# A change to a kernel

A Trainium2 kernel in raw Bass. Each change is traced through the code before it is run; then its result is given, and at the end why.

## The inputs

From the reference program:

~~~python
D_MODEL = 1024
BATCH = 1
SEQ = 1024
DEPTH = 1
GRID_W = 64
CTX_LEN = 256
HEAD_DIM = 64
N_Q_HEADS = 12
N_KV_HEADS = 4
Q_PER_KV = N_Q_HEADS // N_KV_HEADS
ATTN_WIDTH = N_Q_HEADS * HEAD_DIM
KV_WIDTH = N_KV_HEADS * HEAD_DIM
N_FOURIER_GROUPS = 4
FOURIER_GROUP_DIM = 64
FOURIER_WIDTH = N_FOURIER_GROUPS * FOURIER_GROUP_DIM
MIX_WIDTH = FOURIER_WIDTH + ATTN_WIDTH
IN_WIDTH = FOURIER_WIDTH + ATTN_WIDTH + 2 * KV_WIDTH
Q_BLOCK = 128
ROPE_BASE = 10000.0
N_EXPERTS = 16
EC_CAPACITY_FACTOR = 2
D_EXPERT = 2048
N_MOD = 6
NORM_EPS = 1e-6
kernel_name = "hymba_fnet_gqa_ec_moe_dit"
_drawn_inputs = setup_inputs
def setup_inputs(seed: int = 0) -> dict:
    key = jax.random.key(seed)
    ks = jax.random.split(key, 20)
    f32 = jnp.float32
    nrm = lambda k, shp, s: jax.random.normal(k, shp, f32) * s
    return {
        "x": nrm(ks[0], (BATCH, SEQ, D_MODEL), 1.0),
        "c": nrm(ks[1], (BATCH, D_MODEL), 1.0),
        "ctx": nrm(ks[2], (BATCH, CTX_LEN, D_MODEL), 1.0),
        "c_ctx": nrm(ks[3], (D_MODEL,), 1.0),
        "w_mod": nrm(ks[4], (DEPTH, D_MODEL, N_MOD * D_MODEL), 0.5 * D_MODEL ** -0.5),
        "b_mod": nrm(ks[5], (DEPTH, N_MOD * D_MODEL), 0.02),
        "norm_mix_g": 1.0 + nrm(ks[6], (DEPTH, D_MODEL), 0.1),
        "norm_ffn_g": 1.0 + nrm(ks[7], (DEPTH, D_MODEL), 0.1),
        "w_in": nrm(ks[8], (DEPTH, D_MODEL, IN_WIDTH), D_MODEL ** -0.5),
        "w_four": nrm(ks[9], (DEPTH, N_FOURIER_GROUPS, FOURIER_GROUP_DIM, FOURIER_GROUP_DIM), FOURIER_GROUP_DIM ** -0.5),
        "q_norm_g": 1.0 + nrm(ks[10], (DEPTH, HEAD_DIM), 0.1),
        "k_norm_g": 1.0 + nrm(ks[11], (DEPTH, HEAD_DIM), 0.1),
        "w_out": nrm(ks[12], (DEPTH, MIX_WIDTH, D_MODEL), MIX_WIDTH ** -0.5),
        "w_router": nrm(ks[13], (DEPTH, D_MODEL, N_EXPERTS), D_MODEL ** -0.5),
        "w_gate": nrm(ks[14], (DEPTH, N_EXPERTS, D_MODEL, D_EXPERT), D_MODEL ** -0.5),
        "w_up": nrm(ks[15], (DEPTH, N_EXPERTS, D_MODEL, D_EXPERT), D_MODEL ** -0.5),
        "w_down": nrm(ks[16], (DEPTH, N_EXPERTS, D_EXPERT, D_MODEL), D_EXPERT ** -0.5),
        "final_norm_g": 1.0 + nrm(ks[17], (D_MODEL,), 0.1),
    }
def setup_inputs(seed=0):
    import zlib
    import numpy as np
    out = dict(_drawn_inputs(seed))
    spreads = {}
    factors = {'ctx': 8.0,
     'c_ctx': 3.504,
     'b_mod': 4.156,
     'norm_mix_g': 4.409,
     'norm_ffn_g': 3.05,
     'q_norm_g': 8.0,
     'k_norm_g': 8.0}
    for name, (base, spread) in spreads.items():
        noise = np.random.default_rng([zlib.crc32(name.encode()), seed]).standard_normal(out[name].shape)
        drawn = base * np.exp(spread * noise) if base else spread * noise
        out[name] = __import__('jax').numpy.asarray(drawn.astype(out[name].dtype))
    for name, factor in factors.items():
        out[name] = (out[name] * factor).astype(out[name].dtype)
    return out
~~~

## The kernel

This version passes the check below. Parts that the changes do not touch are left out, as marked.

~~~python
from contextlib import ExitStack
import numpy as np
import concourse.bass as bass
from concourse import mybir
P = 128
D = 1024
N = 1024
L = 256
HD = 64
NQ, NKV = 12, 4
REP = NQ // NKV
FG, FD = 4, 64
# ... lines 13 to 17 left out
E = 16
# ... lines 19 to 23 left out
KD = D // P
TL, TC = N // P, L // P
TS = TL + TC
KEYS = N + L
HALF = N // 2 + 1
UC = 512
UM = 256
SCALE = HD ** -0.5 * HD
# ... lines 32 to 36 left out
AX = mybir.AxisListType.X
INPUTS = ["x", "c", "ctx", "c_ctx", "w_mod", "b_mod", "norm_mix_g", "norm_ffn_g", "w_in", "w_four",
          "q_norm_g", "k_norm_g", "w_out", "w_router", "w_gate", "w_up", "w_down", "final_norm_g"]
def constants():
# ... lines 41 to 44 left out
    scale = 1 / np.sqrt(N * FD)
# ... lines 46 to 56 left out
def build(nc, a, out):
# ... lines 58 to 60 left out
    def sem(name):
        return ctx.enter_context(nc.semaphore(name))
# ... lines 63 to 68 left out
    w_in = a["w_in"][0].rearrange("(k p) n -> p k n", p=P)
# ... lines 70 to 74 left out
    q_d = dram("q_scratch", [TL, P, NQ * 2 * P], F32)
    h2_d = dram("h2_scratch", [N, D], F32)
    acc_d = dram("acc_scratch", [N, D], F32)
    with ctx:
        psum = ctx.enter_context(nc.psum_tensor("banks", [P, 8, 512], F32))
        ident = sb("ident", [P, P])
        ones = sb("ones", [P, P])
# ... lines 82 to 116 left out
        s = {n: sem(n) for n in (
# ... lines 118 to 122 left out
        unit_in = [sem(f"unit_in{i}") for i in range(2)]
        row_in = [sem(f"row_in{i}") for i in range(8)]
# ... lines 125 to 140 left out
        def after(eng, sem_, v):
            if not (isinstance(v, int) and v <= 0):
                eng.wait_ge(sem_, v)
        XT, PJ, QT = 0, 2, 5
# ... lines 145 to 147 left out
        with nc.Block() as block:
            @block.sync
            def _(sp):
# ... lines 151 to 159 left out
                for c in (2, 1, 0):
                    sp.dma_start(win[:, :, c * 512:(c + 1) * 512], w_in[:, :, c * 512:(c + 1) * 512]).then_inc(s["win_in"], 16)
# ... lines 162 to 167 left out
                def prep(n, par, kind):
                    if isinstance(n, int) and n == 0:
                        return
                    src = ctx_d[n] if kind == "ctx" else x_d[n - TC]
                    sp.wait_ge(s["xn_done"], n)
                    sp.dma_start(xt[:, :], src).then_inc(s["x_in"], 16)
# ... lines 174 to 196 left out
            def _(pool):
                pool.memset(ident[:, :], 0.0).then_inc(s["pool_order"], 1)
# ... lines 199 to 205 left out
                pool.memset(ss[:, 3, :], EPS * HD).then_inc(s["eps_done"], 1)
                pool.wait_ge(s["eps_done"], 1)
                def prep(n, par, kind):
                    pool.wait_ge(s["ss_done"], n + 1)
                    after(pool, s["xn_done"], n)
                    pool.tensor_tensor(stat[:, 1:2], stat[:, 0:1], eps_c[:, 1:2], ALU.add).then_inc(s["mean_done"], 1)
                    pool.wait_ge(s["mean_done"], n + 1)
                    pool.tensor_tensor(stat[:, 2:3], stat[:, 1:2], eps_c[:, 0:1], ALU.pow).then_inc(s["rstd_done"], 1)
                def norm(n, par, kind):
# ... lines 215 to 218 left out
                    pool.tensor_tensor(sq[:, c0:QK], prj[:, FW + c0:FW + QK], prj[:, FW + c0:FW + QK], ALU.mult).then_inc(s["pool_qk"], 1)
                    pool.tensor_copy(vs[:, n, :, 0, :], prj[:, FW + QK:IN].rearrange("p (h d) -> p h d", d=HD)).then_inc(s["pool_v"], 1)
# ... lines 221 to 224 left out
                    pool.tensor_tensor(ss[:, 1, h0:NH], ss[:, 0, h0:NH], ss[:, 3, h0:NH], ALU.add).then_inc(s["eps_done"], 1)
# ... lines 226 to 229 left out
            def _(act):
# ... lines 231 to 233 left out
                for u in range(NC_UNITS):
                    act.wait_ge(s["unit_used"], u + 1)
                    act.activation(c_rows[:, u * UM:(u + 1) * UM], psum[0:2, u % 2, 0:UM], ACT.Copy).then_inc(s["c_row_done"], 1)
                def prep(n, par, kind):
                    act.wait_ge(s["x_in"], 16 * (n + 1))
                    after(act, s["rstd_done"], n)
                    act.activation(junk[:, :], xt[:, :], ACT.Square, accum_out=stat[:, 0:1]).then_inc(s["ss_done"], 1)
                def turn(n, par, kind):
# ... lines 242 to 246 left out
                    for k in range(KD // 2):
                        i = act.activation(ht[par][:, k, :], psum[:, XT, k * P:(k + 1) * P], ACT.Identity,
                                           scale=mod_col[:, 0, j, k:k + 1], bias=mod_col[:, 1, j, k:k + 1])
                    i.then_inc(s["hTa"], 1)
                def two(n, par, kind):
# ... lines 252 to 258 left out
                    act.activation(prj[:, c0:IN], pj[:, c0:IN], ACT.Copy).then_inc(s["prj_done"], 1)
                def three(n, par, kind):
                    base = (n - TC) * QTG + TC
                    if kind == "ctx":
                        act.wait_ge(s["qkt_done"], n + 1)
                        act.activation(ks[:, 0:2, bass.ds(n * P, P)],
                                       psum[:, QT, 0:2 * P].rearrange("p (h n) -> p h n", n=P), ACT.Copy).then_inc(s["qkt_act"], 4)
                        return
                    act.wait_ge(s["q_out"], (n - TC + 1) * 16)
                    for j in range(0, QTG, 2):
                        act.wait_ge(s["qkt_done"], base + j + 1)
                        src = psum[:, QT, :].rearrange("p (h n) -> p h n", n=P)
                        dst = ks[:, :, bass.ds(n * P, P)] if j == 0 else \
                            qst[:, 2 * (j - 1):2 * j, :, :].rearrange("p h a n -> p (h a) n")
                        act.activation(dst, src, ACT.Copy).then_inc(s["qkt_act"], 1)
                pipeline(act, ((three, -2), (turn, 1), (prep, 2), (two, 0)))
            @block.vector
            def _(dve):
                order = [0]
                def link(ins):
                    order[0] += 1
                    ins.then_inc(s["dve_order"], 1)
# ... lines 281 to 293 left out
                CH = {"lat": 5, "ctx": 2}
                def prep(n, par, kind):
                    dve.wait_ge(s["rstd_done"], n + 1)
                    after(dve, s["xT_done"], 2 * n)
                    dve.tensor_scalar(xn[:, :], xt[:, :], stat[:, 2:3], ROOT, ALU.mult, ALU.mult).then_inc(s["xn_done"], 1)
# ... lines 299 to 306 left out
                def norm(n, par, kind):
# ... lines 308 to 310 left out
                    if isinstance(n, int) and n == TS - 2:
                        dve.wait_ge(s["xn_done"], TS)
                        dve.tensor_copy(c_wide, c_sig[:, :, 0:1].broadcast_to([P, KD, P])).then_inc(s["wide_done"], 1)
# ... lines 314 to 321 left out
                    def chain(ins):
                        count[0] += 1
                        ins.then_inc(s["dve_order"], 1)
                        dve.wait_ge(s["dve_order"], base + count[0])
# ... lines 326 to 333 left out
                    dve.tensor_tensor(hv(qkn[:, QW:QK]), hv(prj[:, FW + QW:FW + QK]),
                                      g_qk[:, 1, :].unsqueeze(1).broadcast_to([P, NKV, HD]), ALU.mult).then_inc(s["v_done"], 1)
                    dve.wait_ge(s["pool_qk"], n + 1)
                    dve.tensor_reduce(ss[:, 0, h0:NH], hv(sq[:, c0:QK]), AX, ALU.add).then_inc(s["ss16_done"], 1)
# ... lines 338 to 341 left out
                    if kind == "lat":
# ... lines 343 to 345 left out
                        for half in range(2):
                            tab = rope[:, 1, t, :].rearrange("p (g s d) -> p g s d", g=2, s=2)[:, :, half, :]
                            i = dve.tensor_tensor(r5[:, :, :, half, :], q5[:, :, :, 1 - half, :],
                                                  tab.unsqueeze(1).broadcast_to([P, NH, 2, HD // 4]), ALU.mult)
                        chain(i)
                        chain(dve.tensor_tensor(hv(qkn[:, :]), hv(qkn[:, :]),
                                                rope[:, 0, t, :].unsqueeze(1).broadcast_to([P, NH, HD]), ALU.mult))
                        chain(dve.tensor_tensor(rot[:, :], rot[:, :], qkn[:, :], ALU.add))
# ... lines 354 to 358 left out
                    if kind == "lat":
                        vq = hv(v[:, 0:QW]).unsqueeze(2).broadcast_to([P, NQ, 2, HD])
                        dve.tensor_copy(hlq[:, :, 0, :, :], vq)
                    chain(dve.tensor_copy(hlk[:, :, 0, :], hv(v[:, QW:QK])))
                    if kind == "lat":
                        dve.tensor_tensor(hlq[:, :, 1, :, :], vq, hlq[:, :, 0, :, :].bitcast(F32), ALU.subtract)
                    dve.tensor_tensor(hlk[:, :, 1, :], hv(v[:, QW:QK]), hlk[:, :, 0, :].bitcast(F32), ALU.subtract).then_inc(s["hl_done"], 1)
                    assert count[0] == CH[kind]
                def three(n, par, kind):
# ... lines 368 to 380 left out
                end = first_order + TC * CH["ctx"] + TL * CH["lat"]
                order[0] = end
                for u in range(NR_UNITS):
                    r = rows[:, u * UM // D, u * UM % D:u * UM % D + UM]
                    dve.wait_ge(s["row_mm"], u + 1)
                    i = dve.tensor_tensor(r, psum[:, ROW_BANKS[u % 6], 0:UM], r, ALU.add).then_inc(s["row_done"], 1)
                dve.wait_ge(s["row_done"], NR_UNITS)
                dve.scalar_tensor_tensor(out=rows[:, SC2, :], in0=rows[:, SC2, :], scalar=1.0, in1=xn[:, :],
                                         op0=ALU.add, op1=ALU.mult).then_inc(s["row_done"], 1)
                dve.wait_ge(s["row_done"], NR_UNITS + 1)
                dve.tensor_scalar(rows[:, SC2, :], rows[:, SC2, :], ROOT, None, ALU.mult)
            @block.tensor
            def _(pe):
                pe.wait_ge(s["ident_done"], 1)
                pe.wait_ge(s["small_in"], 16 * 4)
                pe.transpose(psum[:, 6, 0:5 * KD], vec[:, :], ident[0:5 * KD, 0:5 * KD]).then_inc(s["vec_t"], 1)
# ... lines 397 to 406 left out
                for b in range(2 * KD):
                    i = pe.transpose(psum[:, 7, 2 * b:2 * b + 2], c_rows[:, b * P:(b + 1) * P], ident[0:2, 0:2])
                i.then_inc(s["c_col_done"], 1)
                def turn(n, par, kind):
# ... lines 411 to 413 left out
                    for k in range(KD):
                        i = pe.transpose(psum[:, XT + k // 4, (k % 4) * P:(k % 4 + 1) * P], xn[:, k * P:(k + 1) * P], ident[:, :])
                        if k % 4 == 3:
                            i.then_inc(s["xT_done"], 1)
                def two(n, par, kind):
                    pe.wait_ge(s["hTa"], n + 1)
                    pe.wait_ge(s["hTb"], n + 1)
                    if isinstance(n, int) and n in (0, TC):
                        pe.wait_ge(s["win_in"], 16 if n == 0 else 48)
                    after(pe, s["prj_done"], n)
                    for c in ((1, 0, 2) if kind == "lat" else (2,)):
                        for k in range(KD):
                            i = pe.matmul(psum[:, PJ + c, :], ht[par][:, k, :], win[:, k, c * 512:(c + 1) * 512],
# ... lines 427 to 442 left out
                def three(n, par, kind):
                    if isinstance(n, int) and n == TS - 1:
# ... lines 445 to 449 left out
                    for j in range(QTG if kind == "lat" else 1):
# ... lines 451 to 457 left out
                        for b in range(4):
                            if j == 0:
                                src = k32[:, b * P:(b + 1) * P]
                            else:
                                src = q32[:, (4 * (j - 1) + b) * P:(4 * (j - 1) + b + 1) * P]
                            bank, col = (QT + b // 2, b % 2) if kind == "ctx" else (QT + j % 2, b)
                            i = pe.transpose(psum[:, bank, col * P:(col + 1) * P], src, ident[:, :])
# ... lines 465 to 469 left out
        nc_phase_b(nc, ctx, sem, sb, a, K, psum, ident, ones, rows, aff, eps_c, ks, vs, f_tok, y_t,
                   q_d, h2_d, acc_d, x_d)
        K.close()
        nc_phase_m(nc, ctx, sem, sb, a, psum, ident, rows, aff, eps_c, h2_d, acc_d, w_gate, w_up, w_down, out_d)
def after(eng, sem_, v):
    if not (isinstance(v, int) and v <= 0):
        eng.wait_ge(sem_, v)
def nc_phase_b(nc, ctx, sem, sb, a, K, psum, ident, ones, rows, aff, eps_c, ks, vs, f_tok, y_t,
               q_d, h2_d, acc_d, x_d):
# ... lines 479 to 485 left out
    s = {n: sem("f_" + n) for n in ("wf_zero", "chan_in", "dft_in", "ab_mm", "ab_done", "g_mm", "g_done", "y_mm", "y_done")}
    with nc.Block() as block:
# ... lines 488 to 512 left out
        def _(act):
            for c in range(2):
                for i in range(2):
                    act.wait_ge(s["g_mm"], 2 * c + i + 1)
                    act.activation(gt[:, c, i, 0:HALF - 1], psum[:, 2 * c + i, :], ACT.Copy).then_inc(s["g_done"], 1)
            for c in range(2):
                act.wait_ge(s["y_mm"], 3 * c + 1)
                act.activation(y_t[:, c, 0:HALF - 1], psum[:, 2 * c, :], ACT.Copy).then_inc(s["y_done"], 1)
        @block.tensor
        def _(pe):
# ... lines 523 to 535 left out
                                      start=(t == 0), stop=(t == TL - 1))
                    m.then_inc(s["g_mm"], 1)
            pe.wait_ge(s["ab_done"], 2)
            pe.wait_ge(s["g_done"], 5)
            for c in range(2):
                for (bank, lo, hi, b) in ((2 * c, 0, 512, 1), (2 * c + 1, 1, 512, 2), (7, 512, 513, 1)):
                    o = psum[:, bank, 0:hi - lo] if bank < 7 else psum[:, 7, c:c + 1]
                    pe.matmul(o, ab[:, c, 0, :], gt[:, c, 0, lo:hi], start=True, stop=False)
                    pe.matmul(o, ab[:, c, b, :], gt[:, c, 1, lo:hi], start=False, stop=True).then_inc(s["y_mm"], 1)
    F.close()
    B = ExitStack()
    wout = sb("wout", [P, KD, D], F32, B)
    wrt = sb("wrt", [P, KD, E], F32, B)
    qt = sb("qt", [P, NQ, 2, P], F32R, B)
    pr = [sb(f"pr{i}", [P, KEYS], F32, B) for i in range(6)]
    pth = sb("pth", [P, 4, REP * P], F32R, B)
    ptl = sb("ptl", [P, 4, REP * P], F32R, B)
    diag = [sb(f"diag{i}", [P, REP, P], F32, B) for i in range(2)]
    rbc = sb("rbc", [P, REP * P], F32, B)
    oth = sb("oth", [P, REP * P], F32, B)
    osum = sb("osum", [P, REP * P], F32, B)
    mix = sb("mix", [P, KD, P], F32, B)
    mx = sb("mx", [P, NQ, 4], F32, B)
    nb = sb("nb", [P, NQ], F32, B)
    den = sb("den", [P, NQ, 4], F32, B)
    rden = sb("rden", [P, NQ], F32, B)
    xr = sb("xr", [P, D], F32, B)
    x2 = sb("x2", [P, D], F32, B)
    h2 = sb("h2", [P, D], F32, B)
    junk2 = sb("junk2", [P, D], F32, B)
    h2t = sb("h2t", [P, KD, P], F32, B)
# ... lines 567 to 576 stand in the diff
    KT = TS
    NT = KT * NKV
    PTB, OB, MB = 4, 6, 7
    MISC0 = 2
    def misc(t, j):
        return j if isinstance(t, int) and t == 0 else MISC0 + 10 * (t - 1) + j
    def schedule(eng_step, eng):
        eng_step(0, False, True)
        eng_step(1, True, True)
        with eng.Fori(2, TL) as t:
            eng_step(t, True, True)
        eng_step(TL, True, False)
    def use_numbers(prev, cur):
        names = []
        if prev:
            names += ["R0", "R3", "OP0", "OP1"]
        if cur:
            names += ["R6"]
        if prev:
            names += ["HT0"]
        if cur:
            names += ["R9"]
        if prev:
            names += ["HT1", "RT", "AF"]
        return {n: i for i, n in enumerate(names)}
    def flushes(prev, cur):
        return {sl: sl // 3 - 2 for sl in (0, 3, 6, 9) if (prev if sl < 6 else cur)}
    def items(i, prev, cur):
        g = i // 3 - 1
        if (g < 0 and not prev) or (g >= 0 and not cur):
# ... lines 607 to 615 stand in the diff
                half = (g % 2) * HD
                sp.dma_start(wout[half:half + HD, 3 * (g // 2):3 * (g // 2) + REP, :],
# ... lines 618 to 626 stand in the diff
                    sp.wait_ge(s["x2_done"], t * 2)
                    sp.dma_start(acc_d.rearrange("(t p) d -> t p d", p=P)[t - 1], x2[:, :]).then_inc(s["x2_out"], 16)
                    sp.wait_ge(s["h2b"], t)
                    sp.dma_start(h2_d.rearrange("(t p) d -> t p d", p=P)[t - 1], h2[:, :]).then_inc(s["h2_out"], 16)
            schedule(step, sp)
            sp.wait_ge(s["x2_out"], 16 * TL)
            sp.wait_ge(s["h2_out"], 16 * TL)
        @block.gpsimd
        def _(pool):
            def step(t, prev, cur):
                use = use_numbers(prev, cur)
                if prev:
# ... lines 639 to 651 stand in the diff
                        pool.wait_ge(s["mean"], t)
                        pool.tensor_tensor(st2[:, 2:3], st2[:, 1:2], eps_c[:, 0:1], ALU.pow).then_inc(s["rstd_done"], 1)
            schedule(step, pool)
        @block.scalar
        def _(act):
            def step(t, prev, cur):
# ... lines 658 to 695 stand in the diff
                        act.activation(h2t[:, 0:4, :].rearrange("p k n -> p (k n)"), psum[:, MB, :], ACT.Copy).then_inc(s["misc_free"], 1)
# ... lines 697 to 703 stand in the diff
                    if prev and i == 10:
                        act.wait_ge(s["neg_done"], t)
                        act.activation(lg[:, 1, :], psum[:, MB, 0:E], ACT.Exp, bias=st2[:, 3:4], scale=1.0,
                                       accum_out=lg[:, 2, 0:1]).then_inc(s["lexp"], 1)
                    if prev and i == 11:
                        act.wait_ge(s["misc_mm"], misc(t, use["AF"]) + 1)
                        act.activation(aff[:, bass.ds((t - 1) * P, P)], psum[0:E, MB, 0:P], ACT.Copy).then_inc(s["misc_free"], 1)
            schedule(step, act)
        @block.vector
        def _(dve):
            def step(t, prev, cur):
                use = use_numbers(prev, cur)
                fl = flushes(prev, cur)
                PER0, PER = 2 * NQ, 2 * NQ + 2
                base = 0 if isinstance(t, int) and t == 0 else PER0 + (t - 1) * PER
                count = [0]
                def chain(ins):
                    count[0] += 1
# ... lines 722 to 759 stand in the diff
                        dve.wait_ge(s["misc_mm"], misc(t, use[f"OP{j}"]) + 1)
                        if j == 0:
                            dve.wait_ge(s["x_in"], 16 * t)
                            after(dve, s["x2_out"], 16 * (t - 1))
                            after(dve, s["h2a"], t - 1)
# ... lines 765 to 771 stand in the diff
                                                 op0=ALU.mult, op1=ALU.mult).then_inc(s["h2a"], 1)
                        dve.wait_ge(s["h2a"], t)
                        dve.tensor_tensor(h2[:, :], h2[:, :], rows[:, SH2, :], ALU.add).then_inc(s["h2b"], 1)
                    if prev and i == 10:
                        dve.wait_ge(s["misc_mm"], misc(t, use["RT"]) + 1)
                        chain(dve.tensor_reduce(lg[:, 2, 1:2], psum[:, MB, 0:E], AX, ALU.max))
                        dve.tensor_scalar(st2[:, 3:4], lg[:, 2, 1:2], -1.0, None, ALU.mult).then_inc(s["neg_done"], 1)
                    if prev and i == 11:
                        dve.wait_ge(s["lexp"], t)
                        chain(dve.reciprocal(lg[:, 2, 2:3], lg[:, 2, 0:1]))
                        dve.tensor_scalar(lg[:, 0, :], lg[:, 1, :], lg[:, 2, 2:3], None, ALU.mult).then_inc(s["misc_free"], 1)
# ... lines 783 to 789 stand in the diff
                def times(k):
                    n = NT * t + k
                    g, kt = k // KT, k % KT
                    pe.wait_ge(s["lo_done"], n + 1)
                    if kt == 0:
                        after(pe, s["osum_done"], 4 * t + g)
                    v = vs[:, kt, g % 4, :, :].rearrange("p a d -> p (a d)")
                    pe.matmul(psum[:, OB, 0:REP * P], v, pth[:, k % 4, :], start=(kt == 0), stop=False)
                    ins = pe.matmul(psum[:, OB, 0:REP * P], v, ptl[:, k % 4, :], start=False, stop=(kt == KT - 1))
# ... lines 799 to 839 stand in the diff
                        for k in range(KD):
                            ins = pe.matmul(psum[:, MB, :], mix[:, k, :], wout[:, k, j * 512:(j + 1) * 512],
                                            start=(k == 0), stop=(k == KD - 1))
                        ins.then_inc(s["misc_mm"], 1)
                    if prev and i in (8, 9):
                        j = i - 8
                        pe.wait_ge(s["h2b"], t)
                        misc_free(f"HT{j}")
                        for k in range(4):
                            ins = pe.transpose(psum[:, MB, k * P:(k + 1) * P], h2[:, (4 * j + k) * P:(4 * j + k + 1) * P], ident[:, :])
                        ins.then_inc(s["misc_mm"], 1)
                    if prev and i == 10:
                        misc_free("RT")
                        for k in range(KD):
                            ins = pe.matmul(psum[:, MB, 0:E], h2t[:, k, :], wrt[:, k, :], start=(k == 0), stop=(k == KD - 1))
                        ins.then_inc(s["misc_mm"], 1)
                    if prev and i == 11:
                        misc_free("AF")
                        pe.transpose(psum[0:E, MB, 0:P], lg[:, 0, :], ident[:, :]).then_inc(s["misc_mm"], 1)
            schedule(step, pe)
    B.close()
def nc_phase_m(nc, ctx, sem, sb, a, psum, ident, rows, aff, eps_c, h2_d, acc_d, w_gate, w_up, w_down, out_d):
    G1, SH2, SC2, G2 = range(4)
    M = ExitStack()
    NU = 4
    CH = KD * UC // 2
    NJ = DE // UC
    unit = [sb(f"munit{i}", [P, KD * UC], F32, M) for i in range(NU)]
    top = sb("top", [E, CAP], F32, M)
    topi = sb("topi", [E, CAP], U32, M)
# ... lines 870 to 876 left out
    x_hi, x_lo = (sb(f"x_{n}", [P, KD, P], F32R, M) for n in ("hi", "lo"))
    w_hi, w_lo = ([[sb(f"w_{n}{i}{c}", [P, CH], F32R, M) for c in range(2)] for i in range(2)] for n in ("hi", "lo"))
# ... lines 879 to 887 left out
    s = {n: sem("m_" + n) for n in (
        "top_order", "carried", "top_done", "top_t", "cols_done", "idx_g", "x_in", "x_mm", "x_a", "x_b",
        "gate_mm", "up_mm", "sil_done", "hid_done", "ht_mm", "ht_done", "down_mm", "y_done", "y_out", "sel_done",
        "hi_done", "lo_done", "fg_in", "a_done", "mean", "rstd", "norm_done", "out_done")}
    unit_in = [sem(f"munit_in{i}") for i in range(NU)]
    NX = 4
    xa_in = [sem(f"xa_in{i}") for i in range(NX)]
    xa_out = [sem(f"xa_out{i}") for i in range(NX)]
    Y, HB, XB = 4, 6, 7
    def arrived(e, k):
        v = 3 * NJ // NU * e + k // NU + 1
        return 16 * (v - 1 if k % NU == 2 and not (isinstance(e, int) and e == 0 and k <= 2) else v)
    with nc.Block() as block:
        @block.sync
        def _(sp):
            def load(e, k, src, cols):
                dst = unit[k % NU][:, :].rearrange("p (k n) -> p k n", n=cols)
                if k >= NU or not (isinstance(e, int) and e == 0):
# ... lines 906 to 908 left out
                    else:
                        sp.wait_ge(s["lo_done"], 4 * (NJ * le + lk // 3) + 2 * (lk % 3) + 2)
                sp.dma_start(dst, src).then_inc(unit_in[k % NU], 16)
            def expert(e, first):
                for j in range(NJ):
                    c = slice(j * UC, (j + 1) * UC)
# ... lines 915 to 931 left out
        def _(pool):
            pool.wait_ge(s["cols_done"], 2)
            pool.memset(carry[:, :], 0.0).then_inc(s["carried"], 1)
            def carrier(n):
                pool.wait_ge(s["carried"], n + 1)
                pool.tensor_tensor(carry[:, 1:2], carry[:, 0:1], carry[:, 0:1], ALU.add).then_inc(s["carried"], 1)
            def gather(e):
# ... lines 939 to 942 left out
                carrier(2 * e - 1 if not (isinstance(e, int) and e == 0) else 0)
                pool.indirect_dma_start(out=xe[:, :], out_offset=None, in_=h2_d,
                                        in_offset=bass.IndirectOffsetOnAxis(ap=idx_g[:, 0:1], axis=0)).then_inc(s["x_in"], 16)
            def scatter(e):
# ... lines 947 to 951 left out
                carrier(2 * e + 2 if not (isinstance(e, int) and e == E - 1) else 2 * e + 1)
                pool.indirect_dma_start(out=acc_d, out_offset=bass.IndirectOffsetOnAxis(ap=idx_s[:, 0:1], axis=0),
                                        in_=ysc[:, :], in_offset=None, compute_op=ALU.add).then_inc(s["y_out"], 16)
# ... lines 955 to 961 left out
            for t in range(TL):
                pool.wait_ge(s["a_done"], t + 1)
                pool.tensor_tensor(fst[:, t, 1:2], fst[:, t, 0:1], eps_c[:, 1:2], ALU.add).then_inc(s["mean"], 1)
# ... lines 965 to 967 left out
        def _(act):
            def x_part(e, half):
                act.wait_ge(s["x_mm"], 2 * e + half + 1)
                after(act, s["up_mm"], NJ * e)
                act.activation(x_hi[:, 4 * half:4 * half + 4, :].rearrange("p k n -> p (k n)"), psum[:, XB, :], ACT.Copy).then_inc(s["x_a"], 1)
            def split(e, j, which, c):
                k0 = 3 * j + which
                if c == 0:
                    act.wait_ge(unit_in[k0 % NU], arrived(e, k0))
                    after(act, s["up_mm" if which else "gate_mm"], NJ * e + j)
                act.activation(w_hi[which][c][:, :], unit[k0 % NU][:, c * CH:(c + 1) * CH], ACT.Copy).then_inc(s["hi_done"], 1)
            def gate(e, j):
                st = NJ * e + j
                act.wait_ge(s["gate_mm"], st + 1)
                if not (isinstance(e, int) and e == 0 and j < 2):
                    act.wait_ge(s["hid_done"], st - 1)
                act.activation(sil[j % 2][:, :], psum[:, 2 * (j % 2), :], ACT.Silu).then_inc(s["sil_done"], 1)
            def turn(e, j):
                st = NJ * e + j
                act.wait_ge(s["ht_mm"], st + 1)
                if not (isinstance(e, int) and e == 0 and j < 2):
                    act.wait_ge(s["down_mm"], st - 1)
                act.activation(hidt[j % 2][:, :, :].rearrange("p k n -> p (k n)"), psum[:, HB, :], ACT.Copy).then_inc(s["ht_done"], 1)
# ... lines 991 to 1015 left out
            for t in range(TL):
                act.wait_ge(xa_in[t % NX], 16 * (t // NX + 1))
                after(act, s["a_done"], t)
                act.activation(sqj[:, :], xa[t % NX][:, :], ACT.Square, accum_out=fst[:, t, 0:1]).then_inc(s["a_done"], 1)
# ... lines 1020 to 1025 left out
        def _(dve):
            dve.wait_ge(s["fg_in"], 16)
            dve.tensor_scalar(fgain[:, :], fgain[:, :], ROOT, None, ALU.mult)
            for r in range(CAP // 8):
                v = slice(8 * r, 8 * r + 8)
# ... lines 1031 to 1039 left out
            def x_part(e, half):
                dve.wait_ge(s["x_a"], 2 * e + half + 1)
                k = slice(4 * half, 4 * half + 4)
                dve.tensor_tensor(x_lo[:, k, :].rearrange("p k n -> p (k n)"), psum[:, XB, :],
                                  x_hi[:, k, :].bitcast(F32).rearrange("p k n -> p (k n)"), ALU.subtract).then_inc(s["x_b"], 1)
            def split(e, j, which, c):
                dve.wait_ge(s["hi_done"], 4 * (NJ * e + j) + 2 * which + c + 1)
                dve.tensor_tensor(w_lo[which][c][:, :], unit[(3 * j + which) % NU][:, c * CH:(c + 1) * CH],
                                  w_hi[which][c][:, :].bitcast(F32), ALU.subtract).then_inc(s["lo_done"], 1)
            def hidden(e, j):
# ... lines 1050 to 1052 left out
                if not (isinstance(e, int) and e == 0 and j < 2):
                    dve.wait_ge(s["ht_mm"], st - 1)
                dve.tensor_tensor(hid[j % 2][:, :], sil[j % 2][:, :], psum[:, 2 * (j % 2) + 1, :], ALU.mult).then_inc(s["hid_done"], 1)
            def result(e):
# ... lines 1057 to 1059 left out
                dve.scalar_tensor_tensor(out=ysc[:, :], in0=psum[:, Y:Y + 2, :].rearrange("p a n -> p (a n)"), scalar=gate_s[:, 0:1],
                                         in1=rows[:, G2, :], op0=ALU.mult, op1=ALU.mult).then_inc(s["y_done"], 1)
# ... lines 1062 to 1085 left out
            for t in range(TL):
                dve.wait_ge(s["rstd"], t + 1)
                dve.scalar_tensor_tensor(out=xa[t % NX][:, :], in0=xa[t % NX][:, :], scalar=fst[:, t, 2:3], in1=fgain[:, :],
                                         op0=ALU.mult, op1=ALU.mult).then_inc(s["norm_done"], 1)
        @block.tensor
        def _(pe):
            pe.wait_ge(s["top_done"], 1)
            pe.transpose(psum[:, 0, 0:E], top[:, :], ident[0:E, 0:E]).then_inc(s["top_t"], 1)
            pe.transpose(psum[:, 1, 0:E], topf[:, :], ident[0:E, 0:E]).then_inc(s["top_t"], 1)
# ... lines 1095 to 1103 left out
            def project(e, j, which):
# ... lines 1105 to 1114 left out
                for k in range(KD):
                    if k % 4 == 0:
                        pe.wait_ge(s["lo_done"], 4 * st + 2 * which + k // 4 + 1)
                    hi, lo = (w[which][k // 4][:, (k % 4) * UC:(k % 4 + 1) * UC] for w in (w_hi, w_lo))
# ... lines 1119 to 1181 left out
~~~

## The check

Each version is built for the chip and then run in the instruction-level simulator with its race detector on. The run must end, and the outputs must be finite and agree with the reference within bounds. A version can fail by a data race, a semaphore race, a deadlock, NaN or inf, wrong values, a read of memory that it has not written, or a refusal by the build. The simulator fills memory that was never written with NaN and refuses most reads of bytes that still belong to an earlier tile.

## Change 1, to the kernel above

~~~diff
--- before.py
+++ after.py
@@ -567,10 +567,11 @@
     st2 = sb("st2", [P, 4], F32, B)
     lg = sb("lg", [P, 4, E], F32, B)
     s = {n: sem("b_" + n) for n in (
-        "w_in", "q_in", "s_done", "nb_done", "exp_done", "t_done", "hi_done", "lo_done", "pv_done", "osum_done",
+        "w_in", "s_done", "nb_done", "exp_done", "t_done", "hi_done", "lo_done", "pv_done", "osum_done",
         "rden_done", "diag_done", "misc_mm", "misc_free", "oth_done", "rbc_done", "mix_done", "ymix_done", "x_in",
         "x2_done", "ss_done", "rstd_done", "mean", "h2a", "h2b", "h2_out", "x2_out", "h2t_done", "neg_done", "lexp", "aff_rows",
         "dve_order", "op_sum")}
+    q_in = [sem(f"b_q_in{g}") for g in range(NKV)]
     CH = [(0, 512), (512, 1024), (1024, KEYS)]
     NCH = len(CH)
     NS = NCH * NQ
@@ -607,9 +608,21 @@
             return []
         lo, hi = ((0, 4), (4, 7), (7, 10))[i % 3]
         return [KT * g + k for k in range(lo, hi)]
+    def behind(t, i, prev, cur):
+        if i == 0:
+            return (t - 1, NQ - 1) if prev else None
+        return (t, i - 1) if cur else None
     with nc.Block() as block:
         @block.sync
         def _(sp):
+            def queries(t):
+                src = q_d[t].rearrange("p (g n) -> p g n", g=NKV)
+                for g in range(NKV):
+                    src_g = src[:, g, :]
+                    if not (isinstance(t, int) and t == 0):
+                        sp.wait_ge(s["s_done"], NS * (t - 1) + NCH * REP * (g + 1))
+                    sp.dma_start(qt[:, REP * g:REP * (g + 1), :, :].rearrange("p h a n -> p (h a n)").bitcast(F32), src_g).then_inc(q_in[g], 16)
+            queries(0)
             sp.dma_start(wrt[:, :, :], a["w_router"][0].rearrange("(k p) e -> p k e", p=P)).then_inc(s["w_in"], 16)
             wo = a["w_out"][0]
             for g in range(NKV):
@@ -618,9 +631,8 @@
                              wo[FW + g * REP * HD:FW + (g + 1) * REP * HD, :].rearrange("(r p) n -> p r n", p=HD)).then_inc(s["w_in"], 16)
             sp.dma_start(wout[:, 6:8, :], wo[0:FW, :].rearrange("(k p) n -> p k n", p=P)).then_inc(s["w_in"], 16)
             def step(t, prev, cur):
-                if cur:
-                    after(sp, s["s_done"], t * NS)
-                    sp.dma_start(qt[:, :, :, :].rearrange("p h a n -> p (h a n)").bitcast(F32), q_d[t]).then_inc(s["q_in"], 16)
+                if cur and prev:
+                    queries(t)
                 if prev:
                     after(sp, s["x2_done"], (t - 1) * 2)
                     sp.dma_start(xr[:, :], x_d[t - 1]).then_inc(s["x_in"], 16)
@@ -639,13 +651,13 @@
                     after(pool, s["x2_done"], 2 * (t - 1))
                     pool.tensor_copy(mix[:, 6:8, :], y_t[:, :, bass.ds((t - 1) * P, P)]).then_inc(s["ymix_done"], 1)
                 for i in range(NQ):
-                    if cur:
-                        g, r = i // 3, i % 3
-                        if r == 0:
-                            if f"R{i}" in use:
-                                pool.wait_ge(s["misc_mm"], misc(t, use[f"R{i}"]) + 1)
-                        pool.wait_ge(s["rden_done"], NQ * t + i + 1)
-                        pool.tensor_tensor(diag[g % 2][:, r, :], ident[:, :], rden[:, i:i + 1].broadcast_to([P, P]), ALU.mult).then_inc(s["diag_done"], 1)
+                    if behind(t, i, prev, cur):
+                        tb, h = behind(t, i, prev, cur)
+                        g, r = h // 3, h % 3
+                        if r == 0 and f"R{h}" in use:
+                            pool.wait_ge(s["misc_mm"], misc(t, use[f"R{h}"]) + 1)
+                        pool.wait_ge(s["rden_done"], NQ * tb + h + 1)
+                        pool.tensor_tensor(diag[g % 2][:, r, :], ident[:, :], rden[:, h:h + 1].broadcast_to([P, P]), ALU.mult).then_inc(s["diag_done"], 1)
                     if prev and i == 6:
                         pool.wait_ge(s["ss_done"], t)
                         pool.tensor_tensor(st2[:, 1:2], st2[:, 0:1], eps_c[:, 1:2], ALU.add).then_inc(s["mean"], 1)
@@ -658,38 +670,37 @@
                 use = use_numbers(prev, cur)
                 fl = flushes(prev, cur)
                 for i in range(NQ):
-                    if i in fl:
-                        G = 4 * t + fl[i]
-                        act.wait_ge(s["pv_done"], KT * (G + 1))
-                        after(act, s["osum_done"], G)
-                        if fl[i] % 2 == 0:
-                            act.activation(oth[0:HD, :], psum[HD:P, OB, 0:REP * P], ACT.Copy).then_inc(s["oth_done"], 1)
-                        else:
-                            act.activation(oth[HD:P, :], psum[0:HD, OB, 0:REP * P], ACT.Copy).then_inc(s["oth_done"], 1)
-                        act.wait_ge(s["misc_mm"], misc(t, use[f"R{i}"]) + 1)
-                        after(act, s["mix_done"], G)
-                        act.activation(rbc[:, :], psum[:, MB, 0:REP * P], ACT.Copy).then_inc(s["misc_free"], 1)
-                    ex = list(range(NCH)) if cur else []
                     its = items(i, prev, cur)
-                    while ex or its:
-                        if its:
-                            k = its.pop(0)
+                    ex = behind(t, i, prev, cur)
+                    for c in range(NCH + 1):
+                        if ex and c < NCH:
+                            tb, h = ex
+                            lo, hi = CH[c]
+                            if c == 0:
+                                act.wait_ge(s["nb_done"], NQ * tb + h + 1)
+                                g = h // 3
+                                if not (isinstance(tb, int) and tb == 0 and g < 2):
+                                    act.wait_ge(s["t_done"], KT * (4 * tb + g - 1))
+                            act.activation(pr[(h // 3 % 2) * 3 + h % 3][:, lo:hi], psum[:, (NCH * h + c) % 4, 0:hi - lo], ACT.Exp,
+                                           bias=nb[:, h:h + 1], scale=SCALE, accum_out=den[:, h, c:c + 1]).then_inc(s["exp_done"], 1)
+                        if c == 0 and i in fl:
+                            G = 4 * t + fl[i]
+                            act.wait_ge(s["pv_done"], KT * (G + 1))
+                            after(act, s["osum_done"], G)
+                            if fl[i] % 2 == 0:
+                                act.activation(oth[0:HD, :], psum[HD:P, OB, 0:REP * P], ACT.Copy).then_inc(s["oth_done"], 1)
+                            else:
+                                act.activation(oth[HD:P, :], psum[0:HD, OB, 0:REP * P], ACT.Copy).then_inc(s["oth_done"], 1)
+                            act.wait_ge(s["misc_mm"], misc(t, use[f"R{i}"]) + 1)
+                            after(act, s["mix_done"], G)
+                            act.activation(rbc[:, :], psum[:, MB, 0:REP * P], ACT.Copy).then_inc(s["misc_free"], 1)
+                        if c < len(its):
+                            k = its[c]
                             n = NT * t + k
                             act.wait_ge(s["t_done"], n + 1)
                             if not (isinstance(t, int) and t == 0 and k < 4):
                                 act.wait_ge(s["pv_done"], n - 3)
                             act.activation(pth[:, k % 4, :], psum[:, PTB + k % 2, 0:REP * P], ACT.Copy).then_inc(s["hi_done"], 1)
-                        if ex:
-                            c = ex.pop(0)
-                            lo, hi = CH[c]
-                            b = (NCH * i + c) % 4
-                            if c == 0:
-                                act.wait_ge(s["nb_done"], NQ * t + i + 1)
-                                g = i // 3
-                                if not (isinstance(t, int) and t == 0 and g < 2):
-                                    act.wait_ge(s["t_done"], KT * (4 * t + g - 1))
-                            act.activation(pr[(i // 3 % 2) * 3 + i % 3][:, lo:hi], psum[:, b, 0:hi - lo], ACT.Exp,
-                                           bias=nb[:, i:i + 1], scale=SCALE, accum_out=den[:, i, c:c + 1]).then_inc(s["exp_done"], 1)
                     if prev and i == 8:
                         act.wait_ge(s["misc_mm"], misc(t, use["HT0"]) + 1)
                         after(act, s["neg_done"], t - 1)
@@ -697,7 +708,7 @@
                     if prev and i == 9:
                         act.wait_ge(s["misc_mm"], misc(t, use["HT1"]) + 1)
                         act.activation(h2t[:, 4:8, :].rearrange("p k n -> p (k n)"), psum[:, MB, :], ACT.Copy).then_inc(s["misc_free"], 1)
-                    if prev and i == 5:
+                    if prev and i == 6:
                         act.wait_ge(s["x2_done"], 2 * t)
                         after(act, s["rstd_done"], t - 1)
                         act.activation(junk2[:, :], x2[:, :], ACT.Square, accum_out=st2[:, 0:1]).then_inc(s["ss_done"], 1)
@@ -722,38 +733,41 @@
                     ins.then_inc(s["dve_order"], 1)
                     dve.wait_ge(s["dve_order"], base + count[0])
                 for i in range(NQ):
-                    if cur:
-                        for c, (lo, hi) in enumerate(CH):
-                            b = (NCH * i + c) % 4
+                    its = items(i, prev, cur)
+                    for c in range(NCH + 1):
+                        if cur and c < NCH:
+                            lo, hi = CH[c]
                             dve.wait_ge(s["s_done"], NS * t + NCH * i + c + 1)
-                            ins = dve.tensor_reduce(mx[:, i, c:c + 1], psum[:, b, 0:hi - lo], AX, ALU.max)
-                        chain(ins)
-                        chain(dve.tensor_reduce(mx[:, i, 3:4], mx[:, i, 0:3], AX, ALU.max))
-                        dve.tensor_scalar(nb[:, i:i + 1], mx[:, i, 3:4], -SCALE, None, ALU.mult).then_inc(s["nb_done"], 1)
-                    if i in fl:
-                        G = 4 * t + fl[i]
-                        par = fl[i] % 2
-                        h = slice(par * HD, (par + 1) * HD)
-                        g = fl[i] % 4
-                        dve.wait_ge(s["oth_done"], G + 1)
-                        dve.tensor_tensor(osum[h, :], psum[h, OB, 0:REP * P], oth[h, :], ALU.add).then_inc(s["osum_done"], 1)
-                        dve.wait_ge(s["osum_done"], G + 1)
-                        dve.wait_ge(s["misc_free"], misc(t, use[f"R{i}"]) + 1)
-                        dve.tensor_tensor(mix[h, 3 * (g // 2):3 * (g // 2) + REP, :].rearrange("p r n -> p (r n)"),
-                                          osum[h, :], rbc[h, :], ALU.mult).then_inc(s["mix_done"], 1)
-                    for k in items(i, prev, cur):
-                        n = NT * t + k
-                        dve.wait_ge(s["hi_done"], n + 1)
-                        dve.tensor_tensor(ptl[:, k % 4, :], psum[:, PTB + k % 2, 0:REP * P], pth[:, k % 4, :].bitcast(F32),
-                                          ALU.subtract).then_inc(s["lo_done"], 1)
-                    if cur:
-                        dve.wait_ge(s["exp_done"], NS * t + NCH * (i + 1))
-                        ins = dve.tensor_reduce(den[:, i, 3:4], den[:, i, 0:3], AX, ALU.add)
-                        if not (isinstance(t, int) and t == 0):
-                            dve.wait_ge(s["diag_done"], NQ * (t - 1) + i + 1)
+                            ins = dve.tensor_reduce(mx[:, i, c:c + 1], psum[:, (NCH * i + c) % 4, 0:hi - lo], AX, ALU.max)
+                        if cur and c == NCH - 1:
+                            chain(ins)
+                            chain(dve.tensor_reduce(mx[:, i, 3:4], mx[:, i, 0:3], AX, ALU.max))
+                            dve.tensor_scalar(nb[:, i:i + 1], mx[:, i, 3:4], -SCALE, None, ALU.mult).then_inc(s["nb_done"], 1)
+                        if c < len(its):
+                            k = its[c]
+                            dve.wait_ge(s["hi_done"], NT * t + k + 1)
+                            dve.tensor_tensor(ptl[:, k % 4, :], psum[:, PTB + k % 2, 0:REP * P], pth[:, k % 4, :].bitcast(F32),
+                                              ALU.subtract).then_inc(s["lo_done"], 1)
+                        if c == 0 and i in fl:
+                            G = 4 * t + fl[i]
+                            par = fl[i] % 2
+                            h = slice(par * HD, (par + 1) * HD)
+                            g = fl[i] % 4
+                            dve.wait_ge(s["oth_done"], G + 1)
+                            dve.tensor_tensor(osum[h, :], psum[h, OB, 0:REP * P], oth[h, :], ALU.add).then_inc(s["osum_done"], 1)
+                            dve.wait_ge(s["osum_done"], G + 1)
+                            dve.wait_ge(s["misc_free"], misc(t, use[f"R{i}"]) + 1)
+                            dve.tensor_tensor(mix[h, 3 * (g // 2):3 * (g // 2) + REP, :].rearrange("p r n -> p (r n)"),
+                                              osum[h, :], rbc[h, :], ALU.mult).then_inc(s["mix_done"], 1)
+                    if behind(t, i, prev, cur):
+                        tb, h = behind(t, i, prev, cur)
+                        dve.wait_ge(s["exp_done"], NS * tb + NCH * (h + 1))
+                        ins = dve.tensor_reduce(den[:, h, 3:4], den[:, h, 0:3], AX, ALU.add)
+                        if not (isinstance(tb, int) and tb == 0):
+                            dve.wait_ge(s["diag_done"], NQ * (tb - 1) + h + 1)
                         ins.then_inc(s["op_sum"], 1)
-                        dve.wait_ge(s["op_sum"], NQ * t + i + 1)
-                        dve.reciprocal(rden[:, i:i + 1], den[:, i, 3:4]).then_inc(s["rden_done"], 1)
+                        dve.wait_ge(s["op_sum"], NQ * tb + h + 1)
+                        dve.reciprocal(rden[:, h:h + 1], den[:, h, 3:4]).then_inc(s["rden_done"], 1)
                     if prev and i in (4, 5):
                         j = i - 4
                         c = slice(j * 512, (j + 1) * 512)
@@ -765,7 +779,7 @@
                         dve.tensor_tensor(x2[:, c], psum[:, MB, :], rows[:, G1, c], ALU.mult).then_inc(s["misc_free"], 1)
                         dve.wait_ge(s["misc_free"], misc(t, use[f"OP{j}"]) + 1)
                         dve.tensor_tensor(x2[:, c], x2[:, c], xr[:, c], ALU.add).then_inc(s["x2_done"], 1)
-                    if prev and i == 6:
+                    if prev and i == 7:
                         dve.wait_ge(s["rstd_done"], t)
                         after(dve, s["h2_out"], 16 * (t - 1))
                         dve.scalar_tensor_tensor(out=h2[:, :], in0=x2[:, :], scalar=st2[:, 2:3], in1=rows[:, SC2, :],
@@ -783,7 +797,6 @@
             schedule(step, dve)
         @block.tensor
         def _(pe):
-            pe.wait_ge(s["w_in"], 16 * 6)
             def step(t, prev, cur):
                 use = use_numbers(prev, cur)
                 fl = flushes(prev, cur)
@@ -799,41 +812,46 @@
                     ins.then_inc(s["pv_done"], 1)
                 def misc_free(name):
                     after(pe, s["misc_free"], misc(t, use[name]))
-                if cur:
-                    pe.wait_ge(s["q_in"], 16 * (t + 1))
                 for i in range(NQ):
-                    if cur:
-                        for c, (lo, hi) in enumerate(CH):
+                    its = items(i, prev, cur)
+                    for c in range(NCH + 1):
+                        if cur and c < NCH:
+                            lo, hi = CH[c]
                             n = NCH * i + c
+                            if c == 0 and i % REP == 0:
+                                pe.wait_ge(q_in[i // REP], 16 * (t + 1))
                             if not (isinstance(t, int) and t == 0 and n < 4):
                                 pe.wait_ge(s["exp_done"], NS * t + n - 3)
                             o = psum[:, n % 4, 0:hi - lo]
                             pe.matmul(o, qt[:, i, 0, :], ks[:, i // 3, lo:hi], start=True, stop=False)
                             pe.matmul(o, qt[:, i, 1, :], ks[:, i // 3, lo:hi], start=False, stop=True).then_inc(s["s_done"], 1)
-                    if i in fl:
-                        k0 = KT * (fl[i] + 1)
-                        times(k0 - 2)
-                        times(k0 - 1)
-                        G = 4 * t + fl[i]
-                        pe.wait_ge(s["diag_done"], 3 * (G + 1))
-                        misc_free(f"R{i}")
-                        pe.matmul(psum[:, MB, 0:REP * P], ones[:, :], diag[fl[i] % 2][:, :, :].rearrange("p r n -> p (r n)"),
-                                  start=True, stop=True).then_inc(s["misc_mm"], 1)
-                    for k in items(i, prev, cur):
-                        n = NT * t + k
-                        g, kt = k // KT, k % KT
-                        if kt == 0:
-                            pe.wait_ge(s["exp_done"], 9 * (4 * t + g + 1))
-                        if not (isinstance(t, int) and t == 0 and k < 2):
-                            pe.wait_ge(s["lo_done"], n - 1)
-                        for r in range(REP):
-                            ins = pe.transpose(psum[:, PTB + k % 2, r * P:(r + 1) * P],
-                                               pr[(g % 2) * 3 + r][:, kt * P:(kt + 1) * P], ident[:, :])
-                        ins.then_inc(s["t_done"], 1)
-                        if kt >= 2:
-                            times(k - 2)
+                        if c == 0 and i in fl:
+                            k0 = KT * (fl[i] + 1)
+                            times(k0 - 2)
+                            times(k0 - 1)
+                            G = 4 * t + fl[i]
+                            pe.wait_ge(s["diag_done"], 3 * (G + 1))
+                            misc_free(f"R{i}")
+                            pe.matmul(psum[:, MB, 0:REP * P], ones[:, :], diag[fl[i] % 2][:, :, :].rearrange("p r n -> p (r n)"),
+                                      start=True, stop=True).then_inc(s["misc_mm"], 1)
+                        if c < len(its):
+                            k = its[c]
+                            n = NT * t + k
+                            g, kt = k // KT, k % KT
+                            if kt in (0, 4, 8):
+                                pe.wait_ge(s["exp_done"], 9 * (4 * t + g) + 7 + kt // 4)
+                            if not (isinstance(t, int) and t == 0 and k < 2):
+                                pe.wait_ge(s["lo_done"], n - 1)
+                            for r in range(REP):
+                                ins = pe.transpose(psum[:, PTB + k % 2, r * P:(r + 1) * P],
+                                                   pr[(g % 2) * 3 + r][:, kt * P:(kt + 1) * P], ident[:, :])
+                            ins.then_inc(s["t_done"], 1)
+                            if kt >= 2:
+                                times(k - 2)
                     if prev and i in (4, 5):
                         j = i - 4
+                        if isinstance(t, int) and t == 1 and j == 0:
+                            pe.wait_ge(s["w_in"], 16 * 6)
                         pe.wait_ge(s["mix_done"], 4 * t)
                         pe.wait_ge(s["ymix_done"], t)
                         misc_free(f"OP{j}")
~~~

### Trace

1. Hunks in order.
 - Semaphores: `q_in` becomes four semaphores, one per KV group.
 - `behind` maps slot i to head i-1, and slot 0 to head 11 of the block before.
 - Sync: `queries(t)` makes four loads into `qt`, and block 0 goes ahead of the weights.
 - Pool: `diag` runs one head late.
 - Scalar: exp runs one head late and is interleaved with flushes and items. The square moves from slot 5 to 6.
 - Vector: max, items, flush and den are interleaved, with den one head late. h2 moves from slot 6 to 7.
 - Tensor: the `w_in` wait moves to t=1 slot 4. `q_in` is waited per group, and exp waits fall at kt 0, 4, 8.

2. Query loads. Each `q_d[t]` is [128, 3072]. Viewed as g=4, it gives 768 columns, and `qt[:, 3g:3g+3]` flattens to 3·2·128 = 768 in the same order.
 Overwriting block t-1's group g waits for `s_done` ≥ 36(t-1)+9(g+1). At t=1, g=0 that is 9, exactly heads 0 to 2. The increment sits on the second matmul, the one reading `qt[:, i, 1, :]`, so both reads are covered.
 Could two loads share a semaphore in flight? The tensor engine passes `q_in[i // REP]` ≥ 16t before it makes those scores, so the earlier load has landed.
 Blocks 1 to 7 load under `if cur and prev`, block 0 by `queries(0)`, and step 8 loads none. The last wait is 128 = 16·8, which is met.

3. Removed weight wait. `wout` is first read in OP0 at t=1, slot 4, behind `pe.wait_ge(s["w_in"], 16 * 6)`. The loads number one, four and one, hence 96. `wrt` is first read at t=1 slot 10, later on the same queue. Nothing earlier on that engine reads either, so the move closes.

4. Exp counts across the seam. Step 0 runs heads 0 to 10, which is 33 chunks. Step 1 slot 0 gives (0, 11), chunks 33 to 35. At step 8, slot 0 gives (7, 11) and the other slots give None, for 288 chunks in all. Score banks are `(NCH * h + c) % 4`, so head 11 has banks 1, 2, 3, and 36t is a multiple of 4, so the rotation continues.
 At t=1, n=0 the tensor engine waits for `exp_done` ≥ 33, meaning chunk 32, the last user of bank 0. At n=1 it waits for 34, which is head 11 chunk 0, bank 1. Each overwrite follows the exp of the same bank. That exp follows `nb_done`, which follows all three max reads, so reads by two engines do not meet in one bank.

5. Do transposes read `pr` too early? Group g waits for 9(4t+g)+7 at kt=0: heads 3g and 3g+1 are six chunks, and the seventh is columns 0:512 of the third head, covering kt 0 to 3. kt=4 waits for 8 (columns to 1024) and kt=8 for 9. With g=-1, t=1 the first value is 34, head 11's first chunk.
 The other direction is the exp writing `pr`: it waits for `t_done` ≥ 10(4tb+g-1), all transposes through group g-2, the last user of that half. For head 6 of block 0 that is 10, and group 0 is transposed in slots 3 to 5 while the exp runs in slot 7. For (t-1, 11), g=3, the needed 10(4t-2) was reached long before.

6. Can slot i lock up? Take slot 3, t≥1.
 Tensor: score c0 needs exp of head 1 chunk 2, issued in slot 2. The flush of group -1 needs `lo_done` through kt 9 (slot 2) and `diag_done` 12t (head 11, pool slot 0). Transpose 0 then needs exp of head 2 chunk 0.
 Scalar issues that exp first, ahead of its flush; its `nb_done` came in vector slot 2. So the flush, which waits for `pv_done` and `misc_mm`, cannot withhold it.
 Vector does item 0 before its flush while scalar does flush then item 0. Is that a cycle? The scalar flush waits only on tensor counts and on `osum_done` G and `mix_done` G of earlier flushes, so it runs, copies item 0, and vector follows.
 Tensor item kt=2 calls `times` on kt=0, which waits for `osum_done` 4t. Vector reaches that flush after score c0 and item 0, both already issued by tensor. No edge returns.
 Score c1 needs exp (2, 0); c2 needs exp (2, 1), which scalar issues before item 1. No cycle forms.

7. Item buffers. Scalar writes `pth[:, k % 4, :]` after `pv_done` n-3. At kt=2 that requires the kt=8 product of the former group, done in the flush. `ptl` is written after `hi_done` of the same item. Transposes into bank 4 + k%2 wait for `lo_done` n-1, the reader of item n-2. The OB bank restarts only after `osum_done`, which follows `oth_done`. So the new interleaving keeps each of these pairs ordered.

8. den and diag. At t=1 slot 0 vector waits for `exp_done` 36, reduces `den[:, 11, ...]`, increments `op_sum` to 12 and waits for 12. Step 0 produced 11, so the count is exact. `rden` overwrites wait for `diag_done` 12(tb-1)+h+1; t=2, slot 0 has tb=1 and value 12, right.
 Pool rewrites a `diag` half at heads 0, 3, 6, 9. These lie at slots 1, 4, 7, 10 with tb = t, so `misc(t, use[f"R{h}"])` still names the right flush.
 `nb[:, 11]` is rewritten in slot 11, while its old reader was drained by the den wait of slot 0.

9. Shifted square and h2. Scalar slot 6 waits for `x2_done` 2t (vector slot 5), pool slot 6 makes `rstd_done`, and vector slot 7 makes h2. Tensor slot 8 waits for `h2b`. The misc order R0, R3, OP0, OP1, R6, HT0, R9, HT1, RT, AF is unchanged.
 Could x2 be rewritten early? Vector's own `after(dve, s["h2a"], t - 1)` follows `rstd_done`, which follows the square.
 HT0 needs R6 freed, which scalar does in slot 6. In slot 9 scalar needs R9, which needs HT0 freed at scalar slot 8's end; that is in order.
 The sync engine waits `h2b` t before `queries(t + 1)`, and `h2b` depends on no step t+1 score.

10. Operands and order claims. Engines and memories per instruction are unchanged; no pool instruction touches PSUM. The three max reductions carry one increment, on the last; the Trainium skill, "PSUM — Partial Sum Buffer", states that VectorE's queue is strict FIFO, and the wait on that last one is kept. The chain count stays 24 per block plus 2, so `base` holds. Lines 803 to 811 show only `times`, whose ending is printed.

11. Weighing. Nothing found races, starves or changes values. The riskiest new access is the tensor engine's transpose of a third head's first 512 columns while scalar still writes the rest; `pe.wait_ge(s["exp_done"], 9 * (4 * t + g) + 7 + kt // 4)` closes it. The forecast is that the version passes.

Verdict before the run: it passes the check (chance of passing: 91 in 100).

### Result

The version passed the check.

## Why change 1 passed

A near version failed with a semaphore race:

~~~text
SemaphoreRace: PE (I-4315) waits for semaphore $158 b_q_in >= 16, which can be met by SP (I-2055) (incremented it to 16) and also by SP (I-2058) (incremented it to 64): on hardware the wait may pass after either.
~~~

From that version to this one:

~~~diff
--- before.py
+++ after.py
@@ -568,8 +568,9 @@
     lg = sb("lg", [P, 4, E], F32, B)
     s = {n: sem("b_" + n) for n in (
-        "w_in", "q_in", "s_done", "nb_done", "exp_done", "t_done", "hi_done", "lo_done", "pv_done", "osum_done",
+        "w_in", "s_done", "nb_done", "exp_done", "t_done", "hi_done", "lo_done", "pv_done", "osum_done",
         "rden_done", "diag_done", "misc_mm", "misc_free", "oth_done", "rbc_done", "mix_done", "ymix_done", "x_in",
         "x2_done", "ss_done", "rstd_done", "mean", "h2a", "h2b", "h2_out", "x2_out", "h2t_done", "neg_done", "lexp", "aff_rows",
         "dve_order", "op_sum")}
+    q_in = [sem(f"b_q_in{g}") for g in range(NKV)]
     CH = [(0, 512), (512, 1024), (1024, KEYS)]
     NCH = len(CH)
@@ -621,5 +622,5 @@
                     if not (isinstance(t, int) and t == 0):
                         sp.wait_ge(s["s_done"], NS * (t - 1) + NCH * REP * (g + 1))
-                    sp.dma_start(qt[:, REP * g:REP * (g + 1), :, :].rearrange("p h a n -> p (h a n)").bitcast(F32), src_g).then_inc(s["q_in"], 16)
+                    sp.dma_start(qt[:, REP * g:REP * (g + 1), :, :].rearrange("p h a n -> p (h a n)").bitcast(F32), src_g).then_inc(q_in[g], 16)
             queries(0)
             sp.dma_start(wrt[:, :, :], a["w_router"][0].rearrange("(k p) e -> p k e", p=P)).then_inc(s["w_in"], 16)
@@ -819,5 +820,5 @@
                             n = NCH * i + c
                             if c == 0 and i % REP == 0:
-                                pe.wait_ge(s["q_in"], 16 * (NKV * t + i // REP + 1))
+                                pe.wait_ge(q_in[i // REP], 16 * (t + 1))
                             if not (isinstance(t, int) and t == 0 and n < 4):
                                 pe.wait_ge(s["exp_done"], NS * t + n - 3)
~~~

The easiest place to break is block 0. `queries(0)` issues four loads into `qt` with no wait between them, so all four can be in flight together.

In the near version all four did `.then_inc(s["q_in"], 16)`, and the tensor engine waited for `16 * (NKV * t + i // REP + 1)`, which is 16 for head 0. The message names that wait: b_q_in >= 16 can be met by SP (I-2055), counted to 16, and also by SP (I-2058), counted to 64. I-2058 is likely the fourth load, since 64 = 4·16.

The rule is stated by the message and by the DMA page of the Trainium skill. A DMA's 16 increments arrive from engines that finish independently, so a count short of the sum over the loads in flight does not say which one landed.

Here each load does `.then_inc(q_in[g], 16)`, and the reader waits on `q_in[i // REP]` for `16 * (t + 1)`. Within one group, block t's load first waits for `s_done` ≥ `NS * (t - 1) + NCH * REP * (g + 1)`. Those scores come after the tensor engine has passed `q_in[g]` ≥ 16t. At most one load per semaphore is therefore outstanding, and only its full count meets the wait.

On a chip. No chip run of this version is shown, and a pass in the simulator leaves that open.

The trace in hindsight. The forecast was right. Step 2 decided it: it asked "Could two loads share a semaphore in flight?" and closed it for one group with `q_in` ≥ 16t before the scores that release the next load. Between groups the separate semaphores listed in step 1 do the work; the trace did not spell out that all four loads of block 0 are open together. The recounts agree: 9 for t=1, g=0; 128 at the last wait; 33 and 34 at the seam; 96 for the weights; 12 for `op_sum`. The pass settles, for the simulator, the lock-up question of step 6 and the buffer reuse of steps 5 and 7. No step leans on unseen lines.

To carry over. When one DMA is split into several that are issued without waits between them and that can still be in flight together at the reader's wait, check that each has its own semaphore, or that its reader waits for the sum of all that may still be in flight, and that the next load on a semaphore is issued only after the reader's wait on the earlier one has passed, or after the increments that this wait counts have arrived.
